# A change to a kernel

A Trainium2 kernel in raw Bass. Each change is traced through the code before it is run; then its result is given, and at the end why.

## The inputs

From the reference program:

~~~python
D_MODEL = 1024
BATCH = 1
SEQ = 1024
DEPTH = 1
DEC_BATCH = 8
DEC_SEQ = 1
PAST_LEN = 4096
PAGE_SIZE = 128
N_HEADS = 8
HEAD_DIM = 64
ATT_DIM = N_HEADS * HEAD_DIM
CONV_DIM = D_MODEL - ATT_DIM
CONV_GROUPS = 8
CONV_WIDTH = 3
Q_BLOCK = 128
EPS = 1e-6
SB_BIAS_INIT = -8.0
PROJ_WIDTHS = (CONV_DIM, CONV_DIM, CONV_DIM, CONV_DIM, ATT_DIM, ATT_DIM, ATT_DIM, ATT_DIM)
PROJ_DIM = 4 * CONV_DIM + 4 * ATT_DIM
kernel_name = "hymba_shortconv_stickbreaking_decode_step"
_drawn_inputs = setup_inputs
def setup_inputs(seed: int = 0) -> dict:
    key = jax.random.key(seed)
    ks = jax.random.split(key, 20)
    n_pages = PAST_LEN // PAGE_SIZE
    n_used = DEC_BATCH * n_pages
    n_pool = n_used + max(1, n_used // 4)
    f32 = jnp.float32
    D = D_MODEL
    page_table = jax.random.permutation(ks[0], n_pool)[:n_used].reshape(DEC_BATCH, n_pages).astype(jnp.int32)
    return {
        "x_prompt": jax.random.normal(ks[1], (BATCH, SEQ, D), f32),
        "x_sample": jax.random.normal(ks[2], (DEC_BATCH, DEC_SEQ, D), f32),
        "c_prompt": jax.random.normal(ks[3], (BATCH, D), f32),
        "c_sample": jax.random.normal(ks[4], (DEC_BATCH, D), f32),
        "cache_k": jax.random.normal(ks[5], (DEPTH, n_pool, PAGE_SIZE, N_HEADS, HEAD_DIM), f32),
        "cache_v": jax.random.normal(ks[6], (DEPTH, n_pool, PAGE_SIZE, N_HEADS, HEAD_DIM), f32),
        "state_conv": jax.random.normal(ks[7], (DEPTH, DEC_BATCH, CONV_WIDTH - 1, CONV_DIM), f32),
        "page_table": page_table,
        "w_ada": jax.random.normal(ks[8], (DEPTH, D, 3 * D), f32) * (0.5 * D ** -0.5),
        "b_ada": jax.random.normal(ks[9], (DEPTH, 3 * D), f32) * 0.02,
        "g_pre": 1.0 + 0.01 * jax.random.normal(ks[10], (DEPTH, D), f32),
        "w_in": jax.random.normal(ks[11], (DEPTH, D, PROJ_DIM), f32) * D ** -0.5,
        "conv_w": jax.random.normal(ks[12], (DEPTH, CONV_WIDTH, CONV_DIM), f32) * CONV_WIDTH ** -0.5,
        "g_conv": 1.0 + 0.01 * jax.random.normal(ks[13], (DEPTH, CONV_DIM), f32),
        "b_sb": SB_BIAS_INIT + 0.1 * jax.random.normal(ks[17], (DEPTH, N_HEADS), f32),
        "g_attn": 1.0 + 0.01 * jax.random.normal(ks[14], (DEPTH, ATT_DIM), f32),
        "w_out": jax.random.normal(ks[15], (DEPTH, CONV_DIM + ATT_DIM, D), f32) * (CONV_DIM + ATT_DIM) ** -0.5,
        "g_post": 1.0 + 0.01 * jax.random.normal(ks[16], (DEPTH, D), f32),
    }
def setup_inputs(seed=0):
    import zlib
    import numpy as np
    out = dict(_drawn_inputs(seed))
    spreads = {}
    factors = {'g_pre': 4.568, 'g_conv': 8.0, 'b_sb': 7.991, 'g_attn': 8.0, 'g_post': 8.0}
    for name, (base, spread) in spreads.items():
        noise = np.random.default_rng([zlib.crc32(name.encode()), seed]).standard_normal(out[name].shape)
        drawn = base * np.exp(spread * noise) if base else spread * noise
        out[name] = __import__('jax').numpy.asarray(drawn.astype(out[name].dtype))
    for name, factor in factors.items():
        out[name] = (out[name] * factor).astype(out[name].dtype)
    return out
~~~

## The kernel

This version passes the check below. Parts that the changes do not touch are left out, as marked.

~~~python
from contextlib import ExitStack
import concourse.bass as bass
from concourse import mybir
F32 = mybir.dt.float32
BF16 = mybir.dt.bfloat16
F32R = mybir.dt.float32r
I32 = mybir.dt.int32
ALU = mybir.AluOpType
ACT = mybir.ActivationFunctionType
AX_X = mybir.AxisListType.X
P = 128
D = 1024
KT = D // P
SEQ = 1024
TT = SEQ // P
NB = 8
NT = SEQ + NB
NTP = SEQ + 32
CH = NT // 3
HALF = 512
GROUPS = HALF // P
# ... lines 22 to 37 left out
SLOTS = 32
# ... lines 39 to 41 left out
PJ = 24
# ... lines 43 to 47 left out
UNITS = [(t, b0, nb, h) for t, b0, nb in PARTS for h in range(2)]
NU = len(UNITS)
CARRIED = [u for u, (t, b0, nb, h) in enumerate(UNITS) if t >= 4 and b0 == 0]
CARRIES = [u for u, (t, b0, nb, h) in enumerate(UNITS) if b0 > 0]
R_BA, R_GP, R_CW, R_GC, R_GA, NPAR = 0, 16, 24, 36, 40, 44
LINKS = 8
KS = ((range(0, 1), range(1, 2)), (range(2, 6), range(6, 8)))
def first_col(u):
    return QC - P * UNITS[u][2]
# ... lines 57 to 66 stand in the diff
def stick_breaking_mixer(nc, x_prompt, x_sample, c_prompt, c_sample, cache_k, cache_v, state_conv,
                         page_table, w_ada, b_ada, g_pre, w_in, conv_w, g_conv, b_sb, g_attn, w_out,
                         g_post, y_prompt, y_sample, k_prompt, v_prompt, conv_prompt, k_sample,
                         v_sample, conv_sample):
    ctx = ExitStack()
    with ctx:
# ... lines 73 to 81 left out
        qT = sb("qT", [P, SEQ])
        kT = sb("kT", [P, NT])
        vN = sb("vN", [P, TT, P])
        gcb = sb("gcb", [P, NT])
        gab = sb("gab", [P, NT])
        hcb = sb("hcb", [P, NT])
        ub = sb("ub", [P, 2 + NT])
        bcb = sb("bcb", [P, NT])
        tmp = sb("tmp", [P, NT])
        neg = sb("neg", [P, NT])
        oT = sb("oT", [P, SEQ])
        ssa = sb("ssa", [P, SEQ])
        ssb = sb("ssb", [P, SEQ])
# ... lines 95 to 99 left out
        last2 = sb("last2", [P, 2])
        naught = sb("naught", [P, 2])
# ... lines 102 to 113 left out
        samp = sb("samp", [P, 4, GROUPS, NB])
        tail = sb("tail", [P, GROUPS, 2])
# ... lines 116 to 119 left out
        unseen = sb("unseen", [P, P], BF16)
        ident_b = sb("ident_b", [P, P], BF16)
        ones = sb("ones", [P, P])
        par = sb("par", [P, NPAR])
# ... lines 124 to 135 left out
        yT = xy
# ... lines 137 to 140 left out
        ps = ctx.enter_context(nc.psum_tensor("ps", [P, 8, HALF], F32))
        Z, OB, PJB, DB, MB = 0, 3, 4, 6, 7
# ... lines 143 to 160 left out
        pj_full = sem("pj_full"); pj_free = sem("pj_free")
        ms_full = sem("ms_full"); ms_free = sem("ms_free")
        q_out = sem("q_out"); q_full = [sem(f"q_full{k}") for k in range(2)]
        z_full = sem("z_full"); zc_ready = sem("zc_ready"); exp_done = sem("exp_done")
        ln_done = sem("ln_done"); rise_ready = sem("rise_ready")
        scan_done = sem("scan_done"); carry_ready = sem("carry_ready"); lw_ready = sem("lw_ready")
        lwT_full = sem("lwT_full"); last_ready = sem("last_ready")
        a_ready = sem("a_ready"); pv_done = sem("pv_done")
        o_free = sem("o_free")
# ... lines 170 to 173 left out
        s_abs = sem("s_abs"); s_exp = sem("s_exp"); s_ln = sem("s_ln"); s_min = sem("s_min"); silu_done = sem("silu_done")
        s_sig = sem("s_sig"); s_neg = sem("s_neg")
        ob_ready = sem("ob_ready"); bconv_ready = sem("bconv_ready"); sq_done = sem("sq_done")
        group_done = sem("group_done")
# ... lines 178 to 225 left out
        def _(sp_e):
            def bcast(ap, n):
                return ap.to_broadcast([P, n])
            ada_v = w_ada.rearrange("a (k p) (n c) -> n p (a k) c", p=P, c=HALF)
            x_v = x_prompt.rearrange("b (h t p) d -> h p (b t) d", p=P, h=2)
            ADA_FREE = {2: 1, 3: 2, 4: 3, 5: 4, 7: 5}
            def load_ada(n, src):
                if n >= 2:
                    sp_e.wait_ge(ada_ps, ADA_FREE[n])
                sp_e.dma_start(ada_slot[n % 2], src).then_inc(ada_full[n % 2], 16)
# ... lines 236 to 271 left out
            def load_pair(dst, cache, numbers, full):
                for j in range(2):
                    src = cache[0][bass.ds(numbers[1 - j], 1)].rearrange("a p h d -> (a p) (h d)")
# ... lines 275 to 278 left out
            def load_q(g, k):
                sp_e.dma_start(qb[:, k, :], q_rows[bass.ds(2 * g + k, 1), :].to_broadcast([P, HALF])).then_inc(q_full[k], 16)
            def load_v(seq, rr, used):
                numbers = pair_numbers(seq, 2 * rr)
                if used is not None:
                    sp_e.wait_ge(v_used, used)
                load_pair(vring[:, rr % 4], cache_v, numbers, v_full[rr % 4])
            def load_quad(g, first, t):
                parity, quad = quad_of(t)
                if quad is not None and not (first and parity == 1):
                    for rr in (2 * quad, 2 * quad + 1):
                        load_v(2 * g - parity, rr, None if first and quad < 2 else 16 * g - 8 * parity + quad - 1)
            def body(g, first, last):
# ... lines 292 to 294 left out
                for t in range(SLOTS):
                    for p in pairs_at(t):
# ... lines 297 to 299 left out
                        load_pair(kring[:, p % 4], cache_k, numbers, k_full[p % 4])
                    if first and t == 1:
                        sp_e.wait_ge(qs_copied, 2)
                        sp_e.dma_start(q_rows, qsP[0:NB, :]).then_inc(q_out, 16)
# ... lines 304 to 317 stand in the diff
                            bass.ds(g, 1)].rearrange("a b p t c -> (a b p) t c"), vN[:, :, :]).then_inc(vout, 16)
                    if t == 12:
# ... lines 320 to 326 stand in the diff
                    load_v(NB - 1, rr, NQUAD * (NB - 1) + rr // 2 - 1)
            sp_e.wait_ge(z_full, NU * GROUPS)
            load_wo(WO_ORDER[0])
            sp_e.wait_ge(scan_done, NU * GROUPS)
# ... lines 331 to 337 stand in the diff
            sp_e.wait_ge(prod_ready, 32 * GROUPS)
            xr_v = x_prompt.rearrange("b (t p) d -> t (b p) d", p=P)
            def load_residual(t):
# ... lines 341 to 347 left out
            last_values(range(4, 8))
            sp_e.wait_ge(ms_free, MS * GROUPS)
            sp_e.wait_ge(pj_free, PJ * GROUPS)
# ... lines 351 to 353 left out
            for t in range(TT):
                if t < 4:
                    last_values(range(8 + 2 * t, 10 + 2 * t))
# ... lines 357 to 377 left out
        def _(pool):
# ... lines 379 to 381 left out
            pool.memset(unseen[:, :], HIDE).then_inc(pool_const, 1)
            pool.memset(ident_b[:, :], 0.0).then_inc(pool_const, 1)
# ... lines 384 to 390 left out
            pool.affine_select(out=ident_b[:, :], in_=ident_b[:, :], compare_op=ALU.not_equal, fill=1.0, base=0,
# ... lines 392 to 395 left out
            def decode_scores(g, k, first):
# ... lines 397 to 399 left out
                pool.tensor_tensor(zb[:, :].rearrange("p (h r) -> p h r", h=NH), zd[:, k],
                                   bsb[:, :].unsqueeze(2).to_broadcast([P, NH, PAGES]), ALU.add).then_inc(d_zb, 1)
            def decode_softplus(g, k):
                pool.wait_ge(d_ln, 2 * g + k + 1)
                pool.wait_ge(d_rise, 2 * g + k + 1)
                pool.tensor_tensor(spd[:, :], spd[:, :], zx[:, :], ALU.add).then_inc(d_sp, 1)
            def silu_min(g, k):
                pool.wait_ge(s_ln, 2 * g + k + 1)
                pool.wait_ge(s_neg, 2 * g + k + 1)
                pool.tensor_tensor(tmp[:, :], neg[:, :], tmp[:, :], ALU.add).then_inc(s_min, 1)
            def silu_mul(g, k):
                pool.wait_ge(s_sig, 2 * g + k + 1)
                pool.tensor_tensor((gab if k else gcb)[:, :], (gab if k else gcb)[:, :], tmp[:, :], ALU.mult)\
                    .then_inc(silu_done, 1)
            def body(g, first, last):
                for t in range(SLOTS):
                    for p in pairs_at(t):
                        if p % 16 == 0:
                            pool.wait_ge(q_full[p // 16], 16 * g + 16)
                        pool.wait_ge(k_full[p % 4], 32 * (8 * g + p // 4 + 1))
                        if not (first and p < 2):
                            pool.wait_ge(red_done, 32 * g + p - 1)
# ... lines 422 to 435 stand in the diff
            pool.wait_ge(ss_var, 1)
            pool.tensor_tensor(rs[:, 0:16], ss[:, 0:16], half[:, 0:16], ALU.pow).then_inc(ss_rstd, 1)
            for t in range(TT):
# ... lines 439 to 448 left out
        def _(act):
            def run(out, in_, func, done, **kw):
                nc.scalar.activation(out, in_, func, **kw).then_inc(done, 1)
# ... lines 452 to 460 left out
            for t in range(TT):
# ... lines 462 to 465 left out
                run((tmp if t % 2 else hcb)[:, 0:D], xy[:, t, :], ACT.Square, ssq, accum_out=ss[:, t:t + 1])
# ... lines 467 to 483 left out
            def gate_strips(n):
                act.wait_ge(ada_ps, 5 + n)
                run(ada_cols(HALF * (4 + n), HALF), ps[:, DB, :], ACT.Copy, ada_copied)
# ... lines 487 to 489 left out
            def evac(g, first, last, m):
                act.wait_ge(pj_full, PJ * g + m + 1)
# ... lines 492 to 508 left out
                else:
                    s, c = (m - 9) // 3, (m - 9) % 3
                    buf, off = ((gcb, 0), (gab, 0), (hcb, 0), (ub, 2), (bcb, 0))[s]
                    if m == 9 and not first:
                        act.wait_ge(group_done, g)
                    run(buf[:, off + CH * c:off + CH * (c + 1)], src[:, 0:CH], ACT.Copy, pj_free)
            def silu_step(g, k, step):
                if step == 0:
                    act.wait_ge(pj_free, PJ * g + (15 if k else 12))
                    if k:
                        act.wait_ge(silu_done, 2 * g + 1)
                    run(tmp[:, :], (gab if k else gcb)[:, :], ACT.Abs, s_abs)
                    run(neg[:, :], (gab if k else gcb)[:, :], ACT.Relu, s_neg, scale=-1.0)
                elif step == 1:
                    act.wait_ge(s_abs, 2 * g + k + 1)
                    run(tmp[:, :], tmp[:, :], ACT.Exp, s_exp, scale=-1.0)
                else:
                    act.wait_ge(s_exp, 2 * g + k + 1)
                    run(tmp[:, :], tmp[:, :], ACT.Ln, s_ln, bias=1.0)
            def silu_end(g, k):
                act.wait_ge(s_min, 2 * g + k + 1)
                run(tmp[:, :], tmp[:, :], ACT.Exp, s_sig, scale=-1.0)
            def decode_logs(g, k):
                act.wait_ge(d_zb, 2 * g + k + 1)
                run(zx[:, :], zb[:, :], ACT.Abs, d_abs)
                run(spd[:, :], zb[:, :], ACT.Relu, d_rise)
                act.wait_ge(d_abs, 2 * g + k + 1)
                run(zx[:, :], zx[:, :], ACT.Exp, d_exp, scale=-1.0)
                act.wait_ge(d_exp, 2 * g + k + 1)
                run(zx[:, :], zx[:, :], ACT.Ln, d_ln, bias=1.0)
            def key_rows_copy(g, n, first):
                act.wait_ge(ms_full, MS * g + M_KN0 + n + 1)
                if n == 0 and not first:
                    act.wait_ge(group_done, g)
                if n < 2:
                    run(kN[:, 4 * n:4 * (n + 1), :], ps[:, MB, :].rearrange("p (t c) -> p t c", t=4), ACT.Copy, ms_free)
                else:
                    run(kS[:, bass.ds(g * P, P)], ps[0:NB, MB, 0:P], ACT.Copy, ms_free)
            def out_copy(g):
# ... lines 548 to 553 stand in the diff
                    act.wait_ge(v_used, 16 * g + NQUAD * k)
                run(apad[:, :, :], zb[:, :].rearrange("p (h r) -> p h r", h=NH), ACT.Exp, d_a)
            def weights(g, u, first):
                act.wait_ge(lwT_full, NU * g + u + 1)
                if not (first and u < 4):
                    act.wait_ge(pv_done, NU * g + u - 3)
                run(av[:, u % 4, 0:P * UNITS[u][2]], ps[:, Z + u % 3, 0:P * UNITS[u][2]], ACT.Exp, a_ready)
            def body(g, first, last):
                act.preload_act_table_set(ACT_SET)
                for t in range(SLOTS + 1):
                    u = t - 8
                    if 0 <= u < NU:
# ... lines 566 to 569 left out
                        run(rise[:, u % 2, lo:QC], ps[:, Z + u % 3, 0:QC - lo], ACT.Relu, rise_ready,
                            bias=bsh[:, bass.ds(2 * g + head, 1)])
                        z = sp[:, u % 2, lo:QC]
                        run(z, zc[:, u % 3, lo:QC], ACT.Exp, exp_done)
                        act.wait_ge(exp_done, NU * g + u + 1)
                        run(ps[:, Z + u % 3, 0:QC - lo], z, ACT.Ln, ln_done, bias=1.0)
                    if u >= 1:
# ... lines 577 to 615 stand in the diff
                half_cols = slice(HALF * j, HALF * (j + 1))
                if n == LAST_PV + 1:
                    act.wait_ge(e_w, 1)
                    run(tmp[:, 0:64], tmp[:, 64:128], ACT.Square, e_exp)
# ... lines 620 to 632 left out
                run(ma(t)[:, half_cols], mm_(t)[:, half_cols], ACT.Square, msq, scale=1.0 / 32.0,
                    accum_out=ss[:, col:col + 1])
                if n == SAMPLE_AT + 1:
                    act.wait_ge(s_mix, 1)
                    run(sB, sA, ACT.Square, s_sq, scale=1.0 / 32.0, accum_out=ss[0:NB, 28:29])
        @block.vector
        def _(v):
# ... lines 640 to 647 left out
            v.memset(hT[:, :, SEQ:NTP], 0.0).then_inc(dve_const, 1)
            v.memset(ub[:, 0:2], 0.0).then_inc(dve_const, 1)
            v.memset(ssb[:, :], 0.0).then_inc(dve_const, 1)
            v.memset(keep[:, :, :], 1.0).then_inc(dve_const, 1)
            v.memset(rise[:, :, QC:QC + 1], 0.0).then_inc(dve_const, 1)
            v.memset(naught[:, :], 0.0).then_inc(dve_const, 1)
# ... lines 654 to 664 left out
            v.tensor_tensor(cwk, cnat, cwk, ALU.mult).then_inc(c_silu, 1)
# ... lines 666 to 668 left out
            v.tensor_copy(par[:, :], ps[:, DB, 0:NPAR]).then_inc(par_copied, 1)
# ... lines 670 to 672 left out
            v.tensor_scalar(ss[:, 0:TT], ss[:, 0:TT], 1.0 / D, EPS, ALU.mult, ALU.add).then_inc(var_ready, 1)
# ... lines 674 to 676 left out
            for t in range(TT):
                v.tensor_scalar(xy[:, t, :], xy[:, t, :], rs[:, t:t + 1], None, ALU.mult).then_inc(x_scaled, 1)
            v.tensor_scalar(xs, xs, rs[0:NB, TT:TT + 1], None, ALU.mult).then_inc(x_scaled, 1)
            for n in range(1, 2 * KT, 2):
                v.wait_ge(xT_full, n + 1)
                v.tensor_copy(hT[:, n // 2, HALF:SEQ], ps[:, n % 4, :]).then_inc(xT_dve, 1)
# ... lines 683 to 694 left out
            v.tensor_tensor(hT[:, :, SEQ:NT], hT[:, :, SEQ:NT], mods[:, 0:KT, 1:9], ALU.add).then_inc(h_ready, 1)
            for c in range(3):
                cols = slice(CH * c, min(CH * (c + 1), SEQ))
                for k in range(KT):
                    v.tensor_scalar(hT[:, k, cols], hT[:, k, cols], mods[:, KT + k, 0:1], mods[:, k, 0:1],
                                    ALU.mult, ALU.add).then_inc(h_ready, 1)
            link(v.tensor_scalar(bsh[:, :], bsb[:, :], -CLAMP, None, ALU.add))
            PRO = links[0]
            def gates(n):
                cols = slice(HALF * n, HALF * (n + 1))
                gs = 3 * n
                if n == 0:
                    v.wait_ge(gate_in, 32)
                v.wait_ge(gate_ps, 2 * n + 1)
                v.tensor_tensor(gps[:, cols], ps[0:NB, DB, :], bb[0:NB, cols], ALU.add).then_inc(gate_step, 1)
                v.wait_ge(gate_step, gs + 1)
                v.tensor_tensor(gps[:, cols], gps[:, cols], gp[0:NB, cols], ALU.mult).then_inc(gate_step, 1)
                v.wait_ge(gate_step, gs + 2)
                v.wait_ge(gate_ps, 2 * n + 2)
                v.tensor_tensor(bb[:, cols], ps[:, DB, :], bb[:, cols], ALU.add).then_inc(gate_step, 1)
                v.wait_ge(gate_step, gs + 3)
                v.tensor_tensor(gp[:, cols], gp[:, cols], bb[:, cols], ALU.mult)
                if n == 1:
                    v.memset(ssa[:, :], 0.0).then_inc(ssa_zero, 1)
                    v.wait_ge(ssa_zero, 1)
            def body(g, first, last):
# ... lines 721 to 724 left out
                def decode_log_weights(k):
                    v.wait_ge(ms_full, MS * g + (M_CUM1 if k else M_CUM0) + 1)
                    v.wait_ge(d_sp, 2 * g + k + 1)
                    tot = ps[:, MB, 256:512]
                    lk(v.tensor_tensor_scan(tot, keep[:, :, :].rearrange("p h r -> p (h r)"), tot, 0.0, ALU.mult, ALU.add))
                    zbh = zb[:, :].rearrange("p (h r) -> p h r", h=NH)
                    lk(v.tensor_tensor(zbh[:, :, 1:PAGES], tot.rearrange("p (h r) -> p h r", h=NH)[:, :, 0:PAGES - 1],
                                       zbh[:, :, 1:PAGES], ALU.add))
                    v.tensor_tensor(zb[:, :], ps[:, MB, 0:256], zb[:, :], ALU.add).then_inc(ms_free, 1)
                def own_heads(parity):
                    seq = 2 * g - parity
                    v.wait_ge(v_used, NQUAD * (seq + 1))
                    v.tensor_tensor(om[:, :].rearrange("p (h d) -> p h d", h=NH),
                                    ps[:, DB, :].rearrange("p (h d) -> p h d", h=NH),
                                    e32[:, 0:NH].unsqueeze(2).to_broadcast([P, NH, HD]), ALU.mult).then_inc(d_om, 1)
                def own_heads_copy(parity):
                    seq = 2 * g - parity
                    v.wait_ge(d_oT, seq + 1)
                    v.tensor_copy(osT[:, :, bass.ds(seq, 1)], ps[:, DB, 0:GROUPS].unsqueeze(2)).then_inc(d_free, 1)
                for t in range(SLOTS):
# ... lines 745 to 797 stand in the diff
                v.tensor_reduce(zd[:, t // 16, :, r:r + 2],
                                prod[:, t % 2].rearrange("p (j h d) -> p h j d", j=2, h=NH), AX_X, ALU.add)\
                    .then_inc(red_done, 1)
            def clamp(g, u, first):
                lo, h = first_col(u), UNITS[u][3]
                v.wait_ge(z_full, NU * g + u + 1)
                if not (first and u < 3):
                    v.wait_ge(lwT_full, NU * g + u - 2)
                v.tensor_scalar(zc[:, u % 3, lo:QC], ps[:, Z + u % 3, 0:QC - lo],
                                bsb[:, bass.ds(2 * g + h, 1)], CLAMP, ALU.add, ALU.min).then_inc(zc_ready, 1)
            def log_weights(g, u, first):
# ... lines 809 to 813 left out
                start, sums = 0.0, ps[:, Z + u % 3, 0:QC - lo]
                if u in CARRIED:
                    v.wait_ge(carry_ready, len(CARRIED) * g + CARRIED.index(u) + 1)
                    start = carry[:, h:h + 1]
                v.tensor_tensor_scan(back(sums), back(rise[:, par_, lo + 1:QC + 1]), back(sums),
                                     start, ALU.add, ALU.add).then_inc(scan_done, 1)
                v.wait_ge(scan_done, NU * g + u + 1)
                if u in CARRIES:
                    v.tensor_scalar(carry[:, h:h + 1], sums[:, 0:1], rise[:, par_, 0:1], None, ALU.add)\
# ... lines 823 to 825 left out
            def out_copy(g):
                v.wait_ge(pv_done, NU * (g + 1))
                v.wait_ge(o_free, g + 1)
# ... lines 829 to 834 stand in the diff
                link(ins, base)
            v.wait_ge(ss_ps, 1)
            v.tensor_scalar(ss[:, 0:16], ps[:, MB, 0:16], 1.0 / HALF, EPS, ALU.mult, ALU.add).then_inc(ss_var, 1)
            def last_sequence():
                v.wait_ge(v_used, NQUAD * NB)
                v.tensor_tensor(om[:, :].rearrange("p (h d) -> p h d", h=NH), ps[:, DB, :].rearrange("p (h d) -> p h d", h=NH),
                                e32[:, 0:NH].unsqueeze(2).to_broadcast([P, NH, HD]), ALU.mult).then_inc(d_om, 1)
            def decode_rows():
# ... lines 843 to 845 left out
                blk = lambda k: tmp[:, 32 * k:32 * k + 32].rearrange("p (g b) -> p g b", g=GROUPS)
                chan = lambda row: par[:, row:row + GROUPS].unsqueeze(2).to_broadcast([P, GROUPS, NB])
                lk(v.tensor_tensor(blk(2), stT[:, :, :, 0], chan(R_CW), ALU.mult))
                lk(v.tensor_tensor(blk(4), stT[:, :, :, 1], chan(R_CW + 4), ALU.mult))
                lk(v.tensor_tensor(blk(2), blk(2), blk(4), ALU.add))
                lk(v.tensor_tensor(blk(4), samp[:, 0], chan(R_CW + 8), ALU.mult))
                lk(v.tensor_tensor(blk(2), blk(2), blk(4), ALU.add))
                lk(v.tensor_tensor(blk(2), blk(2), samp[:, 1], ALU.mult))
                v.tensor_copy(blk(3), osT[:, :, :]).then_inc(e_w, 1)
                v.wait_ge(e_w, 1)
                lk(v.tensor_tensor(blk(4), blk(2), chan(R_GC), ALU.mult))
                lk(v.tensor_tensor(blk(5), blk(3), chan(R_GA), ALU.mult))
                v.tensor_tensor(blk(6), blk(4), samp[:, 2], ALU.mult).then_inc(e_ysT, 1)
                v.tensor_tensor(blk(7), blk(5), samp[:, 3], ALU.mult).then_inc(e_ysT, 1)
# ... lines 860 to 866 left out
            def sample_mix():
# ... lines 868 to 870 left out
                v.scalar_tensor_tensor(sA, sB, rs[0:NB, 17:18], sA, ALU.mult, ALU.add).then_inc(s_mix, 1)
            def sample_var():
                v.wait_ge(s_sq, 1)
                v.tensor_scalar(ss[0:NB, 22:23], ss[0:NB, 28:29], EPS, None, ALU.add).then_inc(s_var, 1)
            def sample_out():
# ... lines 876 to 878 left out
                v.tensor_tensor(sA, sA, kring[0:NB, TT % 4].rearrange("p j c -> p (j c)"), ALU.add).then_inc(ys_ready, 1)
            v.wait_ge(ss_rstd, 1)
            for n in range(OUT_UNITS):
# ... lines 882 to 894 left out
                v.scalar_tensor_tensor(mm_(t)[:, half_cols], ps[:, 2 * (n % 3) + 1, :], rs[:, 8 + t:9 + t],
                                       ma(t)[:, half_cols], ALU.mult, ALU.add).then_inc(m_ready, 1)
# ... lines 897 to 903 left out
                v.scalar_tensor_tensor(ss[:, 20 + t % 2:21 + t % 2], ss[:, sq:sq + 1], EPS, ss[:, sq + 1:sq + 2],
                                       ALU.add, ALU.add).then_inc(m_var, 1)
# ... lines 906 to 909 left out
                for cols in ([slice(0, D)] if t < TT - 1 else [slice(0, HALF), slice(HALF, D)]):
# ... lines 911 to 913 left out
                    v.tensor_tensor(yo(t)[:, cols], yo(t)[:, cols], residual[:, cols], ALU.add).then_inc(y_ready, 1)
        @block.tensor
        def _(pe):
            def mm(out, l, r, start, stop):
                return nc.tensor.matmul(out, l, r, start=start, stop=stop, skip_group_check=True)
# ... lines 919 to 963 left out
            strips(DB, lambda k: hT[:, k, SEQ:NTP], 4).then_inc(qs_ps, 1)
            pe.wait_ge(ada_copied, 4)
            def gate_strips(n):
                if n:
                    pe.wait_ge(gate_step, 3)
                else:
                    pe.wait_ge(qs_copied, 2)
                strips(DB, lambda k: cT[:, k, :], 5 + 2 * n).then_inc(ada_ps, 1)
            def gate_sums(n):
                pe.wait_ge(ada_copied, 5 + n)
                mm(ps[0:NB, DB, :], e32[:, 1:9], ada_cols(2048 + HALF * n, HALF), True, True).then_inc(gate_ps, 1)
                pe.wait_ge(gate_step, 3 * n + 1)
                mm(ps[:, DB, :], e32[:, 0:1].to_broadcast([P, P]), ada_cols(2048 + HALF * n, HALF), True, True)\
                    .then_inc(gate_ps, 1)
            def body(g, first, last_):
                def project(m, part, chunk, ks=range(KT)):
                    if first and part == Q_:
                        pe.wait_ge(h_ready, 1 + KT * (chunk + 1))
                    if ks[0] == 0:
                        if chunk == 0:
                            pe.wait_ge(w_full[part % 2], 16 * (4 * g + part // 2 + 1))
                        if not (first and m < 2):
                            pe.wait_ge(pj_free, PJ * g + m - 1)
# ... lines 987 to 991 left out
                def values(m):
                    pe.wait_ge(pj_free, PJ * g + m - 1)
                    if m == 6:
                        pe.wait_ge(w_full[V_ % 2], 16 * (4 * g + V_ // 2 + 1))
                    if m < 8:
                        for j in range(4):
                            for k in range(KT):
                                t = 4 * (m - 6) + j
                                last = mm(ps[:, PJB + m % 2, P * j:P * (j + 1)], hT[:, k, P * t:P * (t + 1)],
                                          wsl[:, V_ % 2, k, :], k == 0, k == KT - 1)
                    else:
                        for k in range(KT):
                            last = mm(ps[0:NB, PJB + m % 2, 0:P], hT[:, k, SEQ:NT], wsl[:, V_ % 2, k, :], k == 0, k == KT - 1)
# ... lines 1005 to 1008 left out
                def query_rows():
                    pe.wait_ge(qs_copied, 1)
                    mm(ps[0:NB, DB, :], e32[:, 0:NB], qsP[:, :], True, True).then_inc(qs_ps, 1)
                def cumulate(k):
                    misc_ready(M_CUM1 if k else M_CUM0)
                    pe.wait_ge(d_sp, 2 * g + k + 1)
                    mm(ps[:, MB, 0:256], ntri[:, :].bitcast(F32), spd[:, :], True, True)
                    mm(ps[:, MB, 256:512], nones[:, :].bitcast(F32), spd[:, :], True, True).then_inc(ms_full, 1)
                def page_values(t):
                    parity, quad = quad_of(t)
                    if quad is None or (first and parity == 1):
                        return
                    value_quad(2 * g - parity, quad)
                def own_heads_T(parity):
                    pe.wait_ge(d_om, 2 * g - parity + 1)
                    heads_T(2 * g - parity)
                def scores(u):
                    t, b0, nb, _ = UNITS[u]
                    if u == 0:
                        pe.wait_ge(pj_free, PJ * g + 6)
# ... lines 1029 to 1044 stand in the diff
                    for j in range(nb):
                        last = nc.tensor.transpose(ps[:, Z + u % 3, P * j:P * (j + 1)],
                                                   zc[:, u % 3, lo + P * j:lo + P * (j + 1)], ident[:, :])
                    last.then_inc(lwT_full, 1)
                def outputs(u):
                    t, b0, nb, _ = UNITS[u]
                    pe.wait_ge(a_ready, NU * g + u + 2)
                    if u == 0:
                        pe.wait_ge(pj_free, PJ * g + 8)
                        if not first:
                            pe.wait_ge(ob_ready, g)
                    if u == 8:
                        pe.wait_ge(o_free, g + 1)
                    cols = slice(P * (t % 4), P * (t % 4 + 1))
                    for j in range(nb):
                        for h in range(2):
                            o = mm(ps[HD * h:HD * (h + 1), OB, cols], vN[:, b0 + j, HD * h:HD * (h + 1)],
                                   av[:, (u + h) % 4, P * j:P * (j + 1)],
                                   j == 0 and (t < 4 or b0 > 0), j == nb - 1 and b0 == 0)
                            if j == nb - 1:
                                o.then_inc(pv_done, 1)
                def key_rows(n):
                    misc_ready(M_KN0 + n)
                    if n < 2:
                        for j in range(4):
                            last = nc.tensor.transpose(ps[:, MB, P * j:P * (j + 1)],
                                                       kT[:, P * (4 * n + j):P * (4 * n + j + 1)], ident[:, :])
                    else:
                        last = nc.tensor.transpose(ps[0:NB, MB, 0:P], kT[:, SEQ:NT], ident[:, :])
                    last.then_inc(ms_full, 1)
                for t in range(8):
                    if t < 3:
                        project(t, Q_, t)
                    elif t < 6:
                        project(t, K_, t - 3)
                    else:
                        values(t)
                    if first and t == 0:
# ... lines 1083 to 1092 stand in the diff
                    u = t - 8
                    if u < NU and u % 2 == 0:
                        scores(u)
# ... lines 1096 to 1104 left out
                        turn(u - 1)
                    project(m, GC_ + (m - 9) // 3, (m - 9) % 3, ks[1])
                    if t == 12:
# ... lines 1108 to 1118 stand in the diff
                own_heads_T(0)
                cumulate(1)
            def value_quad(seq, quad):
# ... lines 1122 to 1125 left out
                for rr in (2 * quad, 2 * quad + 1):
                    pe.wait_ge(v_full[rr % 4], v_fill(seq, rr))
                for j in range(4):
                    rr = 2 * quad + j // 2
                    last = mm(ps[32 * j:32 * j + NH, DB, :], apad[:, :, 4 * quad + j], vring[:, rr % 4, j % 2, :],
                              quad == 0, quad == NQUAD - 1)
                last.then_inc(v_used, 1)
            def v_fill(seq, rr):
                return 32 * (4 * seq + rr // 4 + 1)
            def heads_T(seq):
                for c in range(GROUPS):
                    last = mm(ps[:, DB, c:c + 1], om[:, P * c:P * (c + 1)], ones[:, 0:1], True, True)
                last.then_inc(d_oT, 1)
            run_groups(pe, body)
            def conv_rows():
                pe.wait_ge(d_free, NB)
                for c in range(GROUPS):
                    nc.tensor.transpose(ps[0:NB, DB, P * c:P * (c + 1)], samp[:, 0, c, :], ident[:, :])
                pe.wait_ge(ss_var, 1)
                for c in range(GROUPS):
                    last = nc.tensor.transpose(ps[0:2, MB, P * c:P * (c + 1)], tail[:, c, :], ident[:, :])
# ... lines 1147 to 1174 left out
            pe.wait_ge(group_done, GROUPS - 1)
            for n in range(3):
                if n == 1:
                    pe.wait_ge(ob_ready, GROUPS)
                if n == 2:
                    pe.wait_ge(pj_free, PJ * GROUPS)
                out_unit(n, range(GROUPS - 1))
            pe.wait_ge(group_done, GROUPS)
# ... lines 1183 to 1225 left out
~~~

## The check

Each version is built for the chip and then run in the instruction-level simulator with its race detector on. The run must end, and the outputs must be finite and agree with the reference within bounds. A version can fail by a data race, a semaphore race, a deadlock, NaN or inf, wrong values, a read of memory that it has not written, or a refusal by the build. The simulator fills memory that was never written with NaN and refuses most reads of bytes that still belong to an earlier tile.

## Change 1, to the kernel above

~~~diff
--- before.py
+++ after.py
@@ -57,10 +57,10 @@
 def pairs_at(slot):
     if slot < 8:
         return (2 * slot, 2 * slot + 1)
-    i = slot - 8
-    return () if i % 3 == 2 else (16 + i - i // 3,)
+    late = [s for s in range(8, SLOTS) if s % 2 or s % 6 == 2]
+    return (16 + late.index(slot),) if slot in late else ()
 def quad_of(slot):
-    for parity, slots in ((1, (1, 2, 4, 6, 7, 8, 10, 12)), (0, (18, 20, 22, 24, 26, 28, 30, 32))):
+    for parity, slots in ((1, (1, 3, 6, 8, 10, 12, 14, 16)), (0, (20, 22, 24, 26, 28, 30, 32, 33))):
         if slot in slots:
             return parity, slots.index(slot)
     return 0, None
@@ -304,14 +304,13 @@
                         sp_e.wait_ge(q_out, 16)
                         load_q(g, 0)
                         load_q(g, 1)
+                        load_ada(7, ada_v[5])
                     if not first and t == 3:
                         sp_e.wait_ge(prod_ready, 32 * g)
                         load_q(g, 1)
-                    if first and t == 5:
-                        load_ada(7, ada_v[5])
                     if first and t == 18:
                         sp_e.wait_ge(ada_ps, 6)
-                    load_quad(g, first, t)
+                    load_quad(g, first, t + 2)
                     if t == 10:
                         sp_e.wait_ge(pj_free, PJ * g + 8)
                         sp_e.dma_start(v_prompt.rearrange("a b (t p) (g h) d -> g (a b) p t (h d)", p=P, g=GROUPS)[
@@ -320,7 +319,8 @@
                         sp_e.wait_ge(ms_free, MS * g + M_KN1 + 1)
                         sp_e.dma_start(k_prompt.rearrange("a b (t p) (g h) d -> g (a b) p t (h d)", p=P, g=GROUPS)[
                             bass.ds(g, 1)].rearrange("a b p t c -> (a b p) t c"), kN[:, :, :]).then_inc(kout, 16)
-                load_quad(g, first, SLOTS)
+                for rr in range(2):
+                    load_v(2 * g + 1, rr, 16 * g + 7)
             run_groups(sp_e, body)
             def last_values(rrs):
                 for rr in rrs:
@@ -331,7 +331,7 @@
             load_wo(WO_ORDER[1])
             sp_e.wait_ge(pj_full, PJ * GROUPS - 3)
             load_wo(WO_ORDER[2])
-            last_values(range(4))
+            last_values(range(2, 4))
             sp_e.wait_ge(pj_full, PJ * GROUPS)
             for k in WO_ORDER[3:]:
                 load_wo(k)
@@ -422,14 +422,14 @@
                         pool.tensor_tensor(
                             prod[:, p % 2].rearrange("p (j c) -> p j c", j=2), kring[:, p % 4],
                             qb[:, p // 16].unsqueeze(1).to_broadcast([P, 2, HALF]), ALU.mult).then_inc(prod_ready, 1)
-                    if t == 9:
+                    if t == 8:
                         decode_scores(g, 0, first)
                     if t == 10:
                         decode_softplus(g, 0)
-                    if t in (19, 28):
+                    if t in (18, 28):
                         silu_min(g, t // 28)
-                    if t in (22, 31):
-                        silu_mul(g, t // 31)
+                    if t in (22, 30):
+                        silu_mul(g, t // 30)
                 decode_scores(g, 1, first)
                 decode_softplus(g, 1)
             run_groups(pool, body)
@@ -548,6 +548,14 @@
                 act.wait_ge(pv_done, NU * g + 8)
                 act.wait_ge(kout, 16 * (g + 1))
                 run(oT[:, 0:QC], ps[:, OB, :], ACT.Copy, o_free)
+            def squares(g, half_):
+                if half_ == 0:
+                    act.wait_ge(o_free, g + 1)
+                    act.wait_ge(ob_ready, g + 1)
+                    run(tmp[:, 0:SEQ], oT[:, :], ACT.Square, sq_done)
+                else:
+                    act.wait_ge(bconv_ready, g + 1)
+                    run(gab[:, 0:SEQ], hcb[:, 0:SEQ], ACT.Square, sq_done)
             def decode_a(g, k, first):
                 act.wait_ge(ms_free, MS * g + (M_CUM1 if k else M_CUM0) + 1)
                 if not (first and k == 0):
@@ -577,39 +585,39 @@
                         weights(g, u - 1, first)
                     if t < 8:
                         evac(g, first, last, t)
+                        if t in (6, 7):
+                            key_rows_copy(g, t - 6, first)
                         if t == 7:
-                            key_rows_copy(g, 0, first)
                             evac(g, first, last, 8)
-                            key_rows_copy(g, 1, first)
-                    elif t < SLOTS and u % 2 == 1:
+                        if t in (3, 5) and not first:
+                            squares(g - 1, t // 5)
+                    if t == 19:
+                        out_copy(g)
+                    if t >= 8 and t < SLOTS and u % 2 == 1:
                         evac(g, first, last, 9 + u // 2)
-                    if first and t in (4, 10):
-                        gate_strips(t // 10)
+                    if first and t in (1, 5):
+                        gate_strips(t // 5)
                     if t == 9:
                         key_rows_copy(g, 2, first)
+                    if t in (15, 25):
+                        silu_step(g, t // 25, 0)
+                    if t in (17, 27):
+                        silu_step(g, t // 27, 1)
+                        silu_step(g, t // 27, 2)
+                    if t in (21, 29):
+                        silu_end(g, t // 29)
+                    if t == 9:
+                        decode_logs(g, 0)
                     if t == 19:
-                        out_copy(g)
-                    if t in (16, 17, 18):
-                        silu_step(g, 0, t - 16)
-                    if t in (23, 24, 25):
-                        silu_step(g, 1, t - 23)
-                    if t in (21, 30):
-                        silu_end(g, t // 30)
-                    if t == 10:
-                        decode_logs(g, 0)
-                    if t == 16:
                         decode_a(g, 0, first)
                 evac(g, first, last, 21)
                 decode_logs(g, 1)
                 evac(g, first, last, 22)
                 evac(g, first, last, 23)
                 decode_a(g, 1, first)
-                act.wait_ge(o_free, g + 1)
-                act.wait_ge(ob_ready, g + 1)
-                run(tmp[:, 0:SEQ], oT[:, :], ACT.Square, sq_done)
-                act.wait_ge(bconv_ready, g + 1)
-                run(gab[:, 0:SEQ], hcb[:, 0:SEQ], ACT.Square, sq_done)
             run_groups(act, body, last_differs=True)
+            squares(GROUPS - 1, 0)
+            squares(GROUPS - 1, 1)
             act.wait_ge(ss_rstd, 1)
             for n in range(OUT_UNITS):
                 t, j = divmod(n, 2)
@@ -745,53 +753,64 @@
                     u = t - 8
                     if u >= 1:
                         log_weights(g, u - 1, first)
+                    if t == 14:
+                        decode_log_weights(0)
+                    if t == 18 and not first:
+                        own_heads(1)
+                    if t == 20 and not first:
+                        own_heads_copy(1)
                     if u >= 0 and u % 2 == 0:
                         clamp(g, u, first)
                         clamp(g, u + 1, first)
                     if t > 0:
                         for p in pairs_at(t - 1):
                             reduce_pair(g, p)
-                    if first and t in (6, 12):
-                        gates(t // 12)
-                    if t == 14:
-                        decode_log_weights(0)
-                        if not first:
-                            own_heads(1)
-                    if t == 16 and not first:
-                        own_heads_copy(1)
+                    if not first:
+                        gating(g - 1, t)
+                    if first and t in (0, 5):
+                        gates(t // 5)
                 log_weights(g, NU - 1, first)
+                for p in pairs_at(SLOTS - 1):
+                    reduce_pair(g, p)
                 v.wait_ge(pj_free, PJ * g + 21)
                 lk(v.tensor_tensor(ub[:, 2:2 + NT], ub[:, 2:2 + NT], hcb[:, :], ALU.mult))
                 tap = lambda w: par[:, bass.ds(R_CW + 4 * w + g, 1)]
                 lk(v.tensor_scalar(hcb[:, 0:SEQ], ub[:, 2:2 + SEQ], tap(2), None, ALU.mult))
                 lk(v.scalar_tensor_tensor(hcb[:, 0:SEQ], ub[:, 1:1 + SEQ], tap(1), hcb[:, 0:SEQ], ALU.mult, ALU.add))
                 lk(v.scalar_tensor_tensor(hcb[:, 0:SEQ], ub[:, 0:SEQ], tap(0), hcb[:, 0:SEQ], ALU.mult, ALU.add))
-                out_copy(g)
                 own_heads(0)
                 own_heads_copy(0)
                 decode_log_weights(1)
-                v.wait_ge(silu_done, 2 * g + 2)
-                v.scalar_tensor_tensor(yT[:, bass.ds(GROUPS + g, 1), :].rearrange("p a s -> p (a s)"), oT[:, :],
-                                       par[:, bass.ds(R_GA + g, 1)], gab[:, 0:SEQ], ALU.mult, ALU.mult)
-                v.tensor_tensor_scan(last2[:, ::-1], naught[:, ::-1], ub[:, SEQ:SEQ + 2][:, ::-1], 0.0, ALU.mult, ALU.add)\
-                    .then_inc(last_ready, 1)
-                v.wait_ge(last_ready, g + 1)
-                v.tensor_copy(tail[:, bass.ds(g, 1), :].rearrange("p a s -> p (a s)"), last2[:, :])
-                v.tensor_copy(samp[:, 0, bass.ds(g, 1), :].rearrange("p a s -> p (a s)"), ub[:, 2 + SEQ:2 + NT])
-                v.tensor_copy(samp[:, 2, bass.ds(g, 1), :].rearrange("p a s -> p (a s)"), gcb[:, SEQ:NT])
-                v.tensor_copy(samp[:, 3, bass.ds(g, 1), :].rearrange("p a s -> p (a s)"), gab[:, SEQ:NT])
-                v.wait_ge(pj_free, PJ * g + 24)
-                v.tensor_copy(samp[:, 1, bass.ds(g, 1), :].rearrange("p a s -> p (a s)"), bcb[:, SEQ:NT])
-                v.tensor_tensor(hcb[:, 0:SEQ], hcb[:, 0:SEQ], bcb[:, 0:SEQ], ALU.mult).then_inc(bconv_ready, 1)
-                v.wait_ge(bconv_ready, g + 1)
-                v.scalar_tensor_tensor(yT[:, bass.ds(g, 1), :].rearrange("p a s -> p (a s)"), hcb[:, 0:SEQ],
-                                       par[:, bass.ds(R_GC + g, 1)], gcb[:, 0:SEQ], ALU.mult, ALU.mult)
-                v.wait_ge(sq_done, 2 * g + 1)
-                v.tensor_tensor(ssb[:, :], ssb[:, :], tmp[:, 0:SEQ], ALU.add)
-                v.wait_ge(sq_done, 2 * g + 2)
-                v.tensor_tensor(ssa[:, :], ssa[:, :], gab[:, 0:SEQ], ALU.add).then_inc(group_done, 1)
-                v.wait_ge(group_done, g + 1)
                 assert links[0] == LINKS, links
+            def gating(g, step):
+                if step == 0:
+                    out_copy(g)
+                if step == 1:
+                    v.wait_ge(silu_done, 2 * g + 2)
+                    v.scalar_tensor_tensor(yT[:, bass.ds(GROUPS + g, 1), :].rearrange("p a s -> p (a s)"), oT[:, :],
+                                           par[:, bass.ds(R_GA + g, 1)], gab[:, 0:SEQ], ALU.mult, ALU.mult)
+                if step == 2:
+                    v.tensor_tensor_scan(last2[:, ::-1], naught[:, ::-1], ub[:, SEQ:SEQ + 2][:, ::-1], 0.0, ALU.mult, ALU.add)\
+                        .then_inc(last_ready, 1)
+                    v.wait_ge(last_ready, g + 1)
+                    v.tensor_copy(tail[:, bass.ds(g, 1), :].rearrange("p a s -> p (a s)"), last2[:, :])
+                    v.tensor_copy(samp[:, 0, bass.ds(g, 1), :].rearrange("p a s -> p (a s)"), ub[:, 2 + SEQ:2 + NT])
+                    v.tensor_copy(samp[:, 2, bass.ds(g, 1), :].rearrange("p a s -> p (a s)"), gcb[:, SEQ:NT])
+                    v.tensor_copy(samp[:, 3, bass.ds(g, 1), :].rearrange("p a s -> p (a s)"), gab[:, SEQ:NT])
+                    v.wait_ge(pj_free, PJ * g + 24)
+                    v.tensor_copy(samp[:, 1, bass.ds(g, 1), :].rearrange("p a s -> p (a s)"), bcb[:, SEQ:NT])
+                    v.tensor_tensor(hcb[:, 0:SEQ], hcb[:, 0:SEQ], bcb[:, 0:SEQ], ALU.mult).then_inc(bconv_ready, 1)
+                    v.wait_ge(bconv_ready, g + 1)
+                if step == 3:
+                    v.scalar_tensor_tensor(yT[:, bass.ds(g, 1), :].rearrange("p a s -> p (a s)"), hcb[:, 0:SEQ],
+                                           par[:, bass.ds(R_GC + g, 1)], gcb[:, 0:SEQ], ALU.mult, ALU.mult)
+                if step == 4:
+                    v.wait_ge(sq_done, 2 * g + 1)
+                    v.tensor_tensor(ssb[:, :], ssb[:, :], tmp[:, 0:SEQ], ALU.add)
+                if step == 5:
+                    v.wait_ge(sq_done, 2 * g + 2)
+                    v.tensor_tensor(ssa[:, :], ssa[:, :], gab[:, 0:SEQ], ALU.add).then_inc(group_done, 1)
+                    v.wait_ge(group_done, g + 1)
             def reduce_pair(g, t):
                 v.wait_ge(prod_ready, 32 * g + t + 1)
                 r = 2 * (t % 16)
@@ -829,6 +848,8 @@
                 v.tensor_copy(oT[:, QC:2 * QC], ps[:, OB, :]).then_inc(ob_ready, 1)
                 v.wait_ge(ob_ready, g + 1)
             run_groups(v, body)
+            for step in range(6):
+                gating(GROUPS - 1, step)
             links[0] = 0
             base = PRO + GROUPS * LINKS
             def lk(ins):
@@ -1029,16 +1050,14 @@
                     if not (first and u < 2):
                         pe.wait_ge(a_ready, NU * g + u - 1)
                     diagonal = b0 + nb - 1 == t
+                    if diagonal:
+                        for h in range(2):
+                            mm(ps[:, Z + (u + h) % 3, P * (nb - 1):P * nb], unseen[:, :], ident_b[:, :], True, False)
                     for h in range(2):
                         rows_ = slice(HD * h, HD * (h + 1))
                         z = mm(ps[:, Z + (u + h) % 3, 0:P * nb], qT[rows_, P * t:P * (t + 1)],
-                               kT[rows_, P * b0:P * (b0 + nb)], True, False)
-                        if not diagonal:
-                            z.then_inc(z_full, 1)
-                    if diagonal:
-                        for h in range(2):
-                            mm(ps[:, Z + (u + h) % 3, P * (nb - 1):P * nb], unseen[:, :], ident_b[:, :], False, False)\
-                                .then_inc(z_full, 1)
+                               kT[rows_, P * b0:P * (b0 + nb)], not diagonal, True)
+                        z.then_inc(z_full, 1)
                 def turn(u):
                     lo, nb = first_col(u), UNITS[u][2]
                     pe.wait_ge(lw_ready, NU * g + u + 1)
@@ -1083,10 +1102,10 @@
                         query_rows()
                     if t in (6, 7):
                         key_rows(t - 6)
-                    if first and t == 4:
-                        gate_strips(0)
-                    if first and t == 6:
-                        gate_sums(0)
+                    if first and t in (1, 5):
+                        gate_strips(t // 5)
+                    if first and t in (2, 6):
+                        gate_sums(t // 6)
                     page_values(t)
                 values(8)
                 for t in range(8, SLOTS + 2):
@@ -1108,11 +1127,7 @@
                         cumulate(0)
                     if t == 8:
                         key_rows(2)
-                    if first and t == 9:
-                        gate_strips(1)
-                    if first and t == 12:
-                        gate_sums(1)
-                    if t == 15 and not first:
+                    if t == 18 and not first:
                         own_heads_T(1)
                 outputs(NU - 2)
                 project(23, BC_, 2)
~~~

### Trace

1. Hunks in order.
 - `pairs_at`, `quad_of`: new slot tables.
 - SP: ada load 7 moves to slot 1, quads load two slots early, pages 0 and 1 of the odd sequence load at group end, and the tail starts at `range(2, 4)`.
 - Pool: decode and silu slots move.
 - ACT: `squares` moves into the next group (slots 3 and 5); key copies, `out_copy`, gate strips, silu and decode steps move.
 - DVE: `gating(g-1, step)` runs in slots 0 to 5 of the next group; gates move to 0 and 5, own_heads to 18 and 20; a reduction is added after the loop.
 - PE: the `unseen` matmul precedes z; gate strips, gate sums and own_heads_T move.

2. `pairs_at`. `late` holds the odd slots 9..31 (12) and 8, 14, 20, 26 (4), so 16 pairs: slot 8 gives 16, slot 9 gives 17, slot 31 gives 31. DVE reduces `pairs_at(t - 1)` up to slot 30. Is pair 31 lost? The added loop over `pairs_at(SLOTS - 1)` reduces it, so `red_done` still reaches 32 per group before the Pool's second decode.

3. Value quads. Both tables have eight entries; even sequences end at slots 32 and 33. PE runs to `SLOTS + 2`, so slot 33 exists; its `page_values` call is in omitted lines. SP's `t + 2` covers 2..33. Quad 0 of the odd sequence is at slot 1, which this never names; the group end loads `2 * g + 1`, rr 0 and 1. They replace rr 12 and 13 (quad 6), consumed at v_used 16g+7, exactly the wait. For g=3 this is sequence 7, whose tail now begins at rr 2, with wait 56+1-1=56, after quad 7 of sequence 6. `v_fill` counts stay in order.

4. Does early quad loading block SP? At t=4 it loads quad 2 for slot 6 and waits 16g-7, made by PE slot 1 from data loaded in the previous group. At t=31 it loads quad 7 and waits 16g+6, made in slot 30. No cycle. In the first group `ada_ps` 6 is awaited at t=18, just before the first V load (20=18+2), so the former guard still stands ahead of it.

5. First-group gates. Can DVE waiting in slot 0 deadlock? `gates(0)` needs gate_ps 1 from PE slot 2; that needs ada_copied 5 from ACT slot 1, which needs ada_ps 5 from PE slot 1. Pool can stop at pair 2, which waits red_done 1, giving prod_ready 2. Projections Q0..Q2 need ACT evacuations, not pair reductions. The second sum waits gate_step 1, which DVE supplies. SP's load 7 waits ada_ps 5, made by PE slot 1. Strips(1) at slot 5 wait gate_step 3, already made. `gates(1)` in DVE slot 5 waits on PE slot 6; pairs through 9 are already reduced. The producers of the second `qs_copied`, of `gate_in` and of `w_full` are in omitted lines; no printed line closes a cycle.

6. DB bank. gate_strips(1) overwrites DB only after gate_step 3. The first V quad follows `decode_a` at ACT slot 19, fed by `decode_log_weights(0)` at DVE slot 14, which follows gates(1) on that queue. For later groups: the odd sequence ends at PE slot 16, own_heads at DVE 18 waits v_used 16g, own_heads_T at PE 18 waits d_om, and the copy is at DVE 20. The guard on quad 0 is in omitted lines. `decode_a(g,0)` waits v_used 16g, so apad is not replaced under the odd sequence.

7. Deferred gating, g=1: DVE slot 0 does `out_copy(0)` (ob_ready 1), slot 1 waits silu_done 2, slot 2 makes bconv_ready 1, and slots 4 and 5 wait sq_done 1 and 2. ACT makes these in slots 3 and 5, waiting ob_ready 1 and bconv_ready 1. ACT's slot 6 `key_rows_copy(0)` waits group_done 1, made in DVE slot 5 after ACT slot 5. No cycle. Last group: `gating(GROUPS - 1, step)` and both final squares follow the loops, giving group_done 4 and sq_done 8.

8. Are gating inputs overwritten? gcb, gab, hcb, ub and bcb are written again from evac 9, which waits group_done g. tmp is rewritten by silu at ACT slot 15, after that. OB is written by PE only after `ob_ready, g`. oT's lower half is rewritten at ACT slot 19. kN's first copy waits group_done g, so a shared address would also be covered. Does squares write tmp while Pool's last silu_mul reads it? Before it ACT passed `decode_logs(g-1,1)`, whose d_zb increment follows silu_mul on Pool, and an instruction completes only with all its cores.

9. Silu. k=0: steps at ACT 15 and 17, Pool min 18, end 21, mul 22. k=1: 25, 27, 28, 29, 30. The divisions give indices 0 and 1 correctly. pj_free +12 is reached at ACT slot 13 and +15 at slot 19. silu_done 2g+1 comes from Pool slot 22, before ACT 25.

10. ACT `key_rows_copy` at slots 6 and 7 matches PE transposes in the same slots, before `values(8)` and evac 8. `out_copy` before evac 14 needs pv_done +8 and kout, whose key store needs the key copies at ACT slots 6 and 7 from ACT; PE's project 14 waits pj_free +13, so there is no cycle. Pool decode 0 at slot 8 needs reductions through pair 15, done in DVE slot 8; logs are at ACT 9, softplus at Pool 10, cumulate at PE 12.

11. DVE link count: two decode calls give 4, the ub/hcb chain gives 4, total 8 = LINKS; gating has no `lk`. `own_heads(0)` no longer sits behind out_copy, and waits v_used itself.

12. Scores. For a diagonal unit `unseen` is written with start=True to the last P of the unit's columns in banks Z+u%3 and Z+(u+1)%3. Does z with start=False add stale data in the other columns? The Trainium skill's PSUM page says `first_mm` clears the bits over the whole 2 KiB bank for the written quadrants, and a matmul without it overwrites where bits are clear. The mask spans 128 partitions, so other columns are overwritten and the diagonal block adds the mask. The two h use different banks. z_full still counts 2, each on the final write. Non-diagonal units start themselves.

13. After the loops, conv_rows waits d_free NB, incremented after the gating steps in DVE order; out_unit waits group_done 3, then 4. samp and tail are written by then.

14. Forecast: no printed line yields a fault. The riskiest new access is squares writing tmp and gab in the next group, closed by bconv_ready, the group_done wait in evac 9, and d_zb; the reordered mask accumulation is closed by the bank-wide clear. Residual risk is in omitted first-group waits.

Verdict before the run: it passes the check (chance of passing: 77 in 100).

### Result

The version passed the check. It also gave the right result on a Trainium2 chip.

## Why change 1 passed

A near version deadlocked:

~~~text
DeadlockException: Deadlock detected!
simulate(): machine quiescent with 18 timeline(s) still parked — deadlock:
  Core 0: PL waits for DVE, DVE waits for PE, PE waits for PL.
  The program has branches, so an instruction said to be still to come may never run.
  Core 0: PL is stuck at I-5108 (EventSemaphore, just before kernel.py:400): red_done (Sem166) is 31 and must be >= 32. DVE I-8101 (TensorReduce, kernel.py:815) would add 1, but comes 10 instructions after I-8079, where DVE is stuck; 30 more instructions would add to it.
  Core 0: DVE is stuck at I-8079 (EventSemaphore, just before kernel.py:737): ms_full (Sem147) is 4 and must be >= 5. PE I-10371 (Matmult, kernel.py:937) would add 1
~~~

From that version to this one:

~~~diff
--- before.py
+++ after.py
@@ -771,4 +771,6 @@
                         gates(t // 5)
                 log_weights(g, NU - 1, first)
+                for p in pairs_at(SLOTS - 1):
+                    reduce_pair(g, p)
                 v.wait_ge(pj_free, PJ * g + 21)
                 lk(v.tensor_tensor(ub[:, 2:2 + NT], ub[:, 2:2 + NT], hcb[:, :], ALU.mult))
~~~

The place most easily broken is pair 31. The new `pairs_at` makes slot 31 carry a pair, since `late` ends at 31. DVE reduces `pairs_at(t - 1)` inside `for t in range(SLOTS)`, so the loop looks no further than slot 30, which carries no pair; the last pair it reduces is 30, from slot 29. The added `for p in pairs_at(SLOTS - 1)` with `reduce_pair(g, p)` supplies the 32nd increment before `decode_log_weights(1)`.

The near version lacks only those two lines. Its message shows Pool needing `red_done` 32 with 31 present, most likely the wait in `decode_scores(g, 1, first)`, whose lines are left out. DVE is stuck for `ms_full` 5, which fits the wait in `decode_log_weights(1)`; PE's `cumulate(1)` waits `d_sp`, which Pool's `decode_softplus(g, 1)` would raise. The next `TensorReduce` stands 10 instructions behind DVE's stuck wait, in the next group. That closes the cycle PL, DVE, PE.

In the kernel before the change, slot 31 gave `i` = 23 and `23 % 3 == 2`, so no pair; the last, 31, was in slot 30 and reduced in slot 31.

The deciding rule comes from the code: every pair's reduction must precede the wait that depends on all 32. The message confirms it.

The trace in hindsight. The forecast was right. Step 2 decided it: it counted 16 late pairs, asked whether pair 31 is lost, and named the added loop.

Step 8 says "an instruction completes only with all its cores" and that `d_zb` follows `silu_mul`; the GPSIMD page supports both: an instruction completes only when all eight cores are done, and each core starts the next instruction only after its own share of the one before, so the `d_zb` increment implies that every core has finished `silu_mul`. Group 0's `silu_done` 2 is awaited by DVE only in gating step 1, before ACT's squares through `bconv_ready` for gab but not for tmp. For tmp the `d_zb` wait in `decode_logs(g-1,1)` is what orders the two, as step 8 says, and the pass reports no race there. Step 1 is loose where it says that pages 0 and 1 load at group end: `load_v` for rr 0 and 1 loads two pages each, so it is pages 0 to 3, the whole of quad 0.

Steps 3, 5, 6 and 14 leaned on left-out lines; the pass settles that those first-group waits form no deadlock. Step 12's bank-wide clear is what the PSUM page states.

To carry over. When a slot table moves work into the last slot of a loop, check that a consumer running one slot behind still drains that slot before any wait needing the full count.
